# A change to a kernel

A Trainium2 kernel in Tile. Each change is traced through the code before it is run; then its result is given, and at the end why.

## The inputs

From the reference program:

~~~python
D_MODEL = 1024
BATCH = 1
SEQ = 1024
DEPTH = 1
DEC_BATCH = 1
DEC_SEQ = 64
PAST_LEN = 1024
CHUNK = 64
N_PREV_CHUNKS = 8
BAND_PAST = N_PREV_CHUNKS * CHUNK
BAND = BAND_PAST + CHUNK
HEAD_DIM = 64
H_A = 8
H_B = 8
WIDTH_A = H_A * HEAD_DIM
WIDTH_B = H_B * HEAD_DIM
MIX_WIDTH = WIDTH_A + WIDTH_B
IN_COLS = 3 * WIDTH_A + 3 * WIDTH_B + H_B
REL_CLIP = 128
Q_BLOCK = 128
N_MEM = 256
H_M = 4
HEAD_DIM_M = D_MODEL // H_M
D_FF = 2816
CONV_W = 3
EPS = 1e-6
kernel_name = "hybrid_chunk_band_fox_stream_step"
_drawn_inputs = setup_inputs
def setup_inputs(seed: int = 0) -> dict:
    key = jax.random.key(seed)
    ks = jax.random.split(key, 32)
    f32 = jnp.float32
    L = DEPTH
    la = min(BAND_PAST, PAST_LEN)
    def nrm(k, shape, scale=1.0):
        return jax.random.normal(k, shape, f32) * scale
    def gain(k, shape):
        return 1.0 + 0.1 * nrm(k, shape)
    return {
        'x_prompt': nrm(ks[0], (BATCH, SEQ, D_MODEL)),
        'x_sample': nrm(ks[1], (DEC_BATCH, DEC_SEQ, D_MODEL)),
        'cache_a_k': nrm(ks[2], (L, DEC_BATCH, la, H_A, HEAD_DIM)),
        'cache_a_v': nrm(ks[3], (L, DEC_BATCH, la, H_A, HEAD_DIM)),
        'cache_b_k': nrm(ks[4], (L, DEC_BATCH, PAST_LEN, H_B, HEAD_DIM)),
        'cache_b_v': nrm(ks[5], (L, DEC_BATCH, PAST_LEN, H_B, HEAD_DIM)),
        'cache_b_logf': jax.nn.log_sigmoid(3.0 + nrm(ks[6], (L, DEC_BATCH, PAST_LEN, H_B))),
        'cache_mem_k': nrm(ks[7], (L, DEC_BATCH, N_MEM, H_M, HEAD_DIM_M)),
        'cache_mem_v': nrm(ks[8], (L, DEC_BATCH, N_MEM, H_M, HEAD_DIM_M)),
        'state_conv': nrm(ks[9], (L, DEC_BATCH, CONV_W - 1, D_FF)),
        'mem_prompt': nrm(ks[10], (BATCH, N_MEM, D_MODEL)),
        'w_in': nrm(ks[11], (L, D_MODEL, IN_COLS), D_MODEL ** -0.5),
        'b_f': 3.0 + 0.1 * nrm(ks[12], (L, H_B)),
        'g_qa': gain(ks[13], (L, HEAD_DIM)),
        'g_ka': gain(ks[14], (L, HEAD_DIM)),
        'rel_bias': nrm(ks[15], (L, H_A, 2 * REL_CLIP + 1), 0.1),
        'g_qb': gain(ks[16], (L, HEAD_DIM)),
        'g_kb': gain(ks[17], (L, HEAD_DIM)),
        'w_o': nrm(ks[18], (L, MIX_WIDTH, D_MODEL), MIX_WIDTH ** -0.5),
        'g_norm1': gain(ks[19], (L, D_MODEL)),
        'g_norm2': gain(ks[20], (L, D_MODEL)),
        'g_mem': gain(ks[21], (L, D_MODEL)),
        'w_mq': nrm(ks[22], (L, D_MODEL, D_MODEL), D_MODEL ** -0.5),
        'w_mkv': nrm(ks[23], (L, D_MODEL, 2 * D_MODEL), D_MODEL ** -0.5),
        'g_mq': gain(ks[24], (L, HEAD_DIM_M)),
        'g_mk': gain(ks[25], (L, HEAD_DIM_M)),
        'w_mo': nrm(ks[26], (L, D_MODEL, D_MODEL), D_MODEL ** -0.5),
        'g_norm3': gain(ks[27], (L, D_MODEL)),
        'w_up': nrm(ks[28], (L, D_MODEL, 2 * D_FF), D_MODEL ** -0.5),
        'w_conv': nrm(ks[29], (L, CONV_W, D_FF), CONV_W ** -0.5),
        'b_conv': nrm(ks[30], (L, D_FF), 0.02),
        'w_down': nrm(ks[31], (L, D_FF, D_MODEL), D_FF ** -0.5),
    }
def setup_inputs(seed=0):
    import zlib
    import numpy as np
    out = dict(_drawn_inputs(seed))
    spreads = {}
    factors = {'cache_b_logf': 2.864,
     'g_qa': 7.228,
     'rel_bias': 8.0,
     'g_norm2': 4.99,
     'g_mq': 4.36,
     'b_conv': 5.477}
    for name, (base, spread) in spreads.items():
        noise = np.random.default_rng([zlib.crc32(name.encode()), seed]).standard_normal(out[name].shape)
        drawn = base * np.exp(spread * noise) if base else spread * noise
        out[name] = __import__('jax').numpy.asarray(drawn.astype(out[name].dtype))
    for name, factor in factors.items():
        out[name] = (out[name] * factor).astype(out[name].dtype)
    return out
~~~

## The kernel

This version passes the check below. Parts that the changes do not touch are left out, as marked.

~~~python
from contextlib import ExitStack
import concourse.bass as bass
import concourse.tile as tile
from concourse import mybir
from concourse._compat import with_exitstack
F32 = mybir.dt.float32
F32R = mybir.dt.float32r
ACT = mybir.ActivationFunctionType
ALU = mybir.AluOpType
AX = mybir.AxisListType
PSUM = bass.MemoryType.PSUM
DRAM = bass.MemoryType.DRAM
P = 128
T = 1024
S = 64
N = T + S
D = 1024
KT = 8
NT = T // P
NF = 22
# ... lines 21 to 25 left out
STAGE = 10
# ... lines 27 to 32 left out
H, Q = N // 2, N // 4
ROWS = (0, 4, 1, 5, 2, 6, 3, 7)
NG = NF // 2
@with_exitstack
def hybrid_step(ctx: ExitStack, tc: tile.TileContext, i: dict, o: dict):
    nc = tc.nc
    act, dve, pool, pe = nc.scalar, nc.vector, nc.gpsimd, nc.tensor
    def f32(ap):
        return ap.bitcast(F32)
    act.preload_act_table_set("natural_log_exp_and_others")
    const = ctx.enter_context(tc.tile_pool(name="const", bufs=1, side="left"))
    dram = ctx.enter_context(tc.tile_pool(name="dram", bufs=1, space=DRAM))
    ident = const.tile([P, P], F32, name="ident")
    pool.memset(ident, 0.0)
    pool.affine_select(out=ident, in_=ident, compare_op=ALU.not_equal, fill=1.0, base=0,
                       pattern=[[-1, P]], channel_multiplier=1)
    gcol = const.tile([P, 4, KT], F32, name="gcol")
    mhalf = const.tile([P, 4], F32, name="mhalf")
    dve.memset(mhalf, -0.5)
    gk = const.tile([P, 2, 64], F32, name="gk")
# ... lines 53 to 59 stand in the diff
    negs = dram.tile([8, N], F32, name="negs")
    def rsq(pl, ms, out, n, rows=P):
        y = pl.tile([rows, n], F32, name="rsq_y", bufs=3)
        a = pl.tile([rows, n], F32, name="rsq_a", bufs=3)
        act.activation(y, ms, ACT.Ln)
        act.activation(y, y, ACT.Exp, scale=-0.5)
# ... lines 66 to 68 left out
    small = ctx.enter_context(tc.tile_pool(name="small", bufs=1, side="left"))
    rstd1 = small.tile([P, 9], F32, name="rstd1")
    eps1 = small.tile([P, 9], F32, name="eps1")
# ... lines 72 to 83 left out
    wk = right.enter_context(tc.tile_pool(name="wk", bufs=1, side="right"))
    heads = ExitStack()
    wa = heads.enter_context(tc.tile_pool(name="wa", bufs=1, side="right"))
    def bank(tag):
        return ps.tile([P, 512], F32, name=tag, bufs=1 if tag in ("tq", "O") else 2)
    left = ExitStack()
    xp = left.enter_context(tc.tile_pool(name="xp", bufs=1, side="left"))
    weights = ExitStack()
    wp = weights.enter_context(tc.tile_pool(name="wp", bufs=1, side="left"))
    def quarter_tile(part, name, dt=F32R):
# ... lines 94 to 100 left out
        raw = wp.tile([P, 392], F32, name="wraw", bufs=4)
        nc.sync.dma_start(raw[:, :nw], i["w0"][k] if p == 0 else i["w1"][p - 1, k])
        return raw
    def split_w(p, k, raw):
        nw = 392 if p == 0 else 384
        hi = wp.tile([P, 392], F32R, name="whi", bufs=12)
        lo = wp.tile([P, 392], F32R, name="wlo", bufs=12)
# ... lines 108 to 112 left out
        act.activation(hi, raw, ACT.Copy, scale=gcol[:, 0, k:k + 1])
# ... lines 114 to 123 left out
    def load_stats(t):
        rows = P if t < NT else S
        xn = xns[t] = wk.tile([P, N], F32, name="s", bufs=4)
        nc.sync.dma_start(xn[:rows, :D], i["xn"][t * P:t * P + rows])
    def stats(t):
        rows = P if t < NT else S
# ... lines 130 to 139 left out
    def load_x(c, z):
        if c < 4:
            raw = f32(wk.tile([P, 4, 2, P], F32R, name=("pth", "ptl")[z], bufs=2)).rearrange("p k a t -> p k (a t)")
            nc.sync.dma_start(raw, i["xT"][4 * z:4 * z + 4, :, c * 256:c * 256 + 256].rearrange("k p t -> p k t"))
        else:
            raw = wk.tile([P, N], F32, name="s", bufs=4)[:, :KT * S].rearrange("p (k t) -> p k t", k=KT)
            nc.sync.dma_start(raw, i["xT"][:, :, T:N].rearrange("k p t -> p k t"))
        return raw
# ... lines 148 to 152 left out
    def columns(c, z, raw):
        return [lambda k=k: split_col(c, k, raw[:, k % 4]) for k in range(4 * z, 4 * z + 4)]
# ... lines 155 to 157 left out
        def split():
            act.copy(xs[:, :, 0], raw)
            dve.tensor_tensor(xs[:, :, 1], raw, f32(xs[:, :, 0]), op=ALU.subtract)
# ... lines 161 to 165 left out
    for _ in range(WARM):
# ... lines 167 to 183 left out
    for kind in range(2):
        nc.sync.dma_start(gk[:, kind], i["gqk"][kind, 1:2].broadcast_to([P, 64]))
    xraws = {2: [load_x(2, z) for z in range(2)]}
    load_rows(0)
    ramp = [len(nc.cur_bb.bb.instructions)]
    quad = [bank(tag) for tag in ("tq", "O", "PT", "PT")]
    wt = []
    def square(k):
        raw, total = quads[k // 2][:, k % 2], quads[0][:, 0]
        act.activation(raw, raw, ACT.Square, scale=1.0 / 32)
# ... lines 194 to 197 left out
    def stats4():
        st = bank("pj")[:, :8].rearrange("p (t z) -> p t z", z=2)
        for t in range(4):
            pe.matmul(st[:, t], quads[0][:, 0, t * P:t * P + P], two, start=True, stop=True)
        ms = wk.tile([P, 9], F32, name="ms1", bufs=2)
        dve.tensor_scalar(ms[:, :4], st[:, :, 0], EPS, None, op0=ALU.add)
        rsq(wk, ms[:, :4], rstd1[:, 0:4], 4)
        dve.tensor_scalar(eps1[:, 0:4], ms[:, :4], EPS, None, op0=ALU.mult)
    TERMS = ((0, 0), (1, 0), (0, 1))
    for k in range(KT):
        wt.append(split_w(0, k, wraws[k]))
# ... lines 209 to 212 left out
        if k < KT - 1:
            for a, b in TERMS:
                for t in range(4):
# ... lines 216 to 228 stand in the diff
            self.kl = wa.tile([P, 2, 256], F32R, name="kl", bufs=5)
            self.v = wa.tile([P, 2, 2, 2, 64], F32R, name="v", bufs=5)
            self.q = None
    groups = {}
    def squares(src, rows):
        sq = wk.tile([P, 256], F32, name="sq", bufs=2)
        act.activation(sq[:rows], src, ACT.Square, scale=0.125)
        return sq
    def qk_norm(p, sq, raw, eps_ap, rows, stored=True):
        kind = p // 4
        m = wa.tile([P, 4], F32, name="m", bufs=3)
        r = wa.tile([P, 4], F32, name="r", bufs=3)
        dve.tensor_reduce(m[:rows], sq[:rows].rearrange("p (h d) -> p h d", h=4), axis=AX.X, op=ALU.add)
        qk = wa.tile([P, 4, 2, 64], F32, name="qk", bufs=2)
        if kind == 0:
            pool.tensor_scalar(m[:rows], m[:rows], eps_ap, 1.0, op0=ALU.add, op1=ALU.mult)
            pool.tensor_tensor(r[:rows], m[:rows], mhalf[:rows, 0:4], op=ALU.pow)
            pool.tensor_tensor(qk[:rows], raw[:rows, :256].rearrange("p (h o d) -> p h o d", h=4, o=1).broadcast_to([rows, 4, 2, 64]),
                               r[:rows].rearrange("p (h o d) -> p h o d", o=1, d=1).broadcast_to([rows, 4, 2, 64]), op=ALU.mult)
        else:
            dve.tensor_scalar(m[:rows], m[:rows], eps_ap, None, op0=ALU.add)
            pool.tensor_tensor(r[:rows], m[:rows], mhalf[:rows, 0:4], op=ALU.pow)
            for h in range(4):
                pool.tensor_scalar(qk[:rows, h],
                                   raw[:rows, h * 64:(h + 1) * 64].rearrange("p (o d) -> p o d", o=1).broadcast_to([rows, 2, 64]),
                                   r[:rows, h:h + 1], 1.0, op0=ALU.mult, op1=ALU.mult)
        if not stored:
            return qk, None
        ko = wa.tile([P, 2, 64], F32, name="ko", bufs=2)
        pool.tensor_tensor(ko[:rows], qk[:rows, 2:4].rearrange("p h a d -> p (h a d)")[:, 64:192].rearrange("p (h d) -> p h d", h=2),
                           gk[:rows, kind:kind + 1].broadcast_to([rows, 2, 64]), op=ALU.mult)
        return qk, ko.rearrange("p h d -> p (h d)")
    def gained(*items, at_once=False):
        for n, (hi, lo, src, g, rows) in enumerate(items):
# ... lines 263 to 278 left out
    def place(main, subs):
        for n, f in enumerate(main):
# ... lines 281 to 284 left out
    def products(p, t):
        nw = 392 if p == 0 else 384
        pj = bank("pj")
        def one(n):
# ... lines 289 to 301 stand in the diff
            dve.scalar_tensor_tensor(flog[:, t], pj[:, 384:392], rstd1[:, t:t + 1], bfb, op0=ALU.mult, op1=ALU.add)
# ... lines 303 to 309 stand in the diff
            tq = bank("tq").rearrange("p (a b) -> p a b", a=4)
            if g.q is None:
                g.q = wa.tile([P, 2, 256], F32R, name="q", bufs=2)
            for h in range(4):
                pe.transpose(tq[:, h], qk[:, h].rearrange("p a d -> p (a d)"), ident)
            c = slice(j * P, j * P + P)
            kind = p // 4
            gained((g.kh[:, :, c], g.kl[:, :, c], tq[:, 2:4], gd[:, kind, 1:2], ALL),
                   (g.q[:, :, c], g.q[64:, :, c], tq[:, 0:2], gd[:, kind, 0:1], LOWER), at_once=p == 0 and t < 4)
            vflat = vf.rearrange("p h d -> p (h d)")
            cols = slice((p % 4) * P, (p % 4) * P + P)
            if p >= 4:
                nc.sync.dma_start(o["bk"][t * P:(t + 1) * P, cols], kflat)
                nc.sync.dma_start(o["bv"][t * P:(t + 1) * P, cols], vflat)
            elif t >= 4:
                nc.sync.dma_start(o["ak"][(t - 4) * P:(t - 3) * P, cols], kflat)
                nc.sync.dma_start(o["av"][(t - 4) * P:(t - 3) * P, cols], vflat)
        return norm, turn
    def proj_sample(p, subs):
        nw = 392 if p == 0 else 384
        pj = bank("pj")
# ... lines 331 to 336 left out
        sq = squares(sm[:, 0:256], S)
        vf = wa.tile([P, 2, 64], F32, name="vf", bufs=2)
        act.activation(vf[:S].rearrange("p h d -> p (h d)"), sm[:, 256:384], ACT.Copy, scale=rstd1[:S, 8:9])
        if p == 0:
            dve.scalar_tensor_tensor(flog[:S, 8], sm[:, 384:392], rstd1[:S, 8:9], bfb[:S], op0=ALU.mult, op1=ALU.add)
        qk = ko = None
        def norm():
            nonlocal qk, ko
            qk, ko = qk_norm(p, sq, sm, eps1[:S, 8:9], S)
        def store():
            vflat = vf[:S].rearrange("p h d -> p (h d)")
            cols = slice((p % 4) * P, (p % 4) * P + P)
# ... lines 349 to 355 stand in the diff
        fl = flog.rearrange("p t h -> p (t h)")
        z = wa.tile([P, 72], F32, name="fz")
        u = wa.tile([P, 72], F32, name="fu")
        c = wa.tile([P, 72], F32, name="fc")
        lf = wa.tile([P, 9, 8], F32, name="lf")
        ls = wa.tile([8, S], F32, name="ls")
        lt = cs = None
        def logs():
            act.activation(z, fl, ACT.Abs)
            act.activation(z, z, ACT.Exp, scale=-1.0)
            dve.tensor_scalar(u, z, 1.0, None, op0=ALU.add)
            dve.scalar_tensor_tensor(c, u, -1.0, z, op0=ALU.add, op1=ALU.subtract)
# ... lines 368 to 412 left out
    def load_bias(p):
        for h in range(2):
            if p < 4:
                t = wa.tile([P, T], F32, name="bias", bufs=2)[:, :640]
                head = 2 * p + h
                dve.memset(t[0:64, 576:640], NEG)
                dve.memset(t[64:128, 0:64], NEG)
                nc.sync.dma_start(t[0:64, 0:576], toeplitz(head, 576))
                nc.sync.dma_start(t[64:128, 64:640], toeplitz(head, 576))
            else:
                t = wa.tile([P, T], F32, name="bias", bufs=2)
                head = 2 * (p - 4) + h
                nc.sync.dma_start(t, negc[head:head + 1].broadcast_to([P, T]))
            bias[p, h] = t
# ... lines 427 to 451 left out
            sp = ps.tile([P, 2, 512], F32, name="S", bufs=1).rearrange("p a b -> p (a b)")
# ... lines 453 to 470 left out
        def values(self):
            (a0, a1), (b0, b1) = self.window(0), self.window(1)
            blocks = list(range(a0, b1 + 1))
            self.full = [b for b in blocks if b0 <= b <= a1]
            self.last = blocks[-1]
            self.pts = {}
            r = []
            chunks = [blocks[c:c + 4] for c in range(0, len(blocks), 4)]
            for n, ch in enumerate(chunks):
                r += [lambda ch=ch: self.turn(ch, 0), lambda ch=ch: self.turn(ch, 1)]
                if n:
                    r.append(lambda ch=chunks[n - 1]: self.sum(ch))
            return r + [lambda ch=chunks[-1]: self.sum(ch)]
# ... lines 484 to 524 left out
    todo, late, turns, ends, extra, held = [], [], [], [], [], []
    def substeps(slow=False):
# ... lines 527 to 532 left out
        first = held[:]
# ... lines 534 to 538 left out
    def norms(*ts):
        return [lambda t=t: stats(t) for t in ts] + [lambda: stats_end(ts[0], ts[-1] + 1)]
    def scale_gain():
# ... lines 542 to 545 left out
        raw = raw_of["m", z] = quarter_tile(QUARTERS[z], "mraw", F32)
        nc.sync.dma_start(raw, i["memT"][4 * z:4 * z + 4].rearrange("k p t -> p k t"))
    def split_mem(k):
        z, raw = k // 4, raw_of["m", k // 4]
# ... lines 550 to 553 left out
        raw = raw_of[n, z] = quarter_tile(QUARTERS[z], "mwraw", F32)
        nc.sync.dma_start(raw.rearrange("p k c -> p (k c)"), i["w_mkv"][n, z])
    def split_wm(n, y):
        z, c = y // 2, slice(2 * (y % 2), 2 * (y % 2) + 2)
        if y % 2 == 0:
            wm[n, z] = [quarter_tile(x, f"mw{x}") for x in QUARTERS]
# ... lines 560 to 566 stand in the diff
        for m in range(6 * c, 6 * c + 6):
            k, (a, b) = m // 3, SPLIT[m % 3]
            pe.matmul(mpj[n, t][:, :256], mem[k // 4][a][:, k % 4, t * P:(t + 1) * P], wm[n, k // 4][b][:, k % 4], start=m == 0, stop=m == 3 * KT - 1)
    beside = {2: [lambda z=z: load_mem(z) for z in range(2)], 4: [lambda z=z: load_wm(0, z) for z in range(2)],
              6: [lambda z=z: load_wm(1, z) for z in range(2)], 7: [lambda y=y: split_wm(0, y) for y in range(4)]}
    for z in range(2):
        beside.setdefault(4 + z, []).extend(lambda k=k: split_mem(k) for k in range(4 * z, 4 * z + 4))
    forgetting = []
    units = [Attn(0, g, h) for g in range(4) for h in range(2)]
# ... lines 576 to 582 stand in the diff
        return [lambda: norm_of[t]()]
    def R(t):
        return [lambda: turn_of[t]()]
    def U(n, j):
        return [lambda: units[n].score(j)]
    def V(n):
        units[n].s = {}
        return units[n].values()
    xraw3 = [None, None]
    def load_x3(z):
        xraw3[z] = load_x(3, z)
    def split_x3(z):
        return [lambda k=k: split_col(3, k, xraw3[z][:, k % 4]) for k in range(4 * z, 4 * z + 4)]
# ... lines 596 to 608 stand in the diff
            wt = nextw
        nextw, rawq = [], []
        if p:
            load_bias(p)
        for t in range(NT):
            if p == 0 and t < 4:
                continue
# ... lines 616 to 630 left out
            pj, main = products(p, t)
# ... lines 632 to 666 left out
    kvs, stores, waiting = {}, [], []
    def flush(n):
        while len(waiting) > n:
            waiting.pop(0)()
    def mem_end(n, t):
        pj = mpj.pop((n, t))[:, :256]
        if n == 7:
            kv = wk.tile([P, 256], F32, name="sq", bufs=2)
# ... lines 675 to 678 left out
        cols = slice((n % 4) * 256, (n % 4 + 1) * 256)
        if n < 4:
            ms = mp.tile([P, 1], F32, name="mms", bufs=2)
            r = mp.tile([P, 1], F32, name="mr", bufs=2)
            sq = wk.tile([P, 256], F32, name="sq", bufs=2)
# ... lines 684 to 687 left out
            waiting.append(lambda: nc.sync.dma_start(o["mk"][rows_, cols], kv))
        else:
# ... lines 690 to 695 left out
            else:
                waiting.append(store)
    def mem_turn(n, t):
        kv = kvs.pop((n, t))
        if n < 4:
            tq = bank("PT").rearrange("p (a b) -> p a b", a=4)
            for c in range(2):
                pe.transpose(tq[:, c], kv[:, c * P:(c + 1) * P], ident)
            kt = mp.tile([P, 2, P], F32, name="kt", bufs=3)
            dve.tensor_copy(kt, tq[:, 0:2])
            waiting.append(lambda: nc.sync.dma_start(kmd[n].rearrange("d p t -> p d t")[:, :, t * P:(t + 1) * P], kt))
    class Sample:
        def __init__(self, p):
            self.p = p
            self.ctx = 512 if p < 4 else T
            self.nc = self.ctx // 512
            self.ck, self.cv = (i["cak"], i["cav"]) if p < 4 else (i["cbk"], i["cbv"])
        def load(self):
# ... lines 714 to 729 stand in the diff
            p, n = self.p, self.ctx + S
            b = self.s = wk.tile([P, N], F32, name="s", bufs=4)
            for h in range(2):
                r = slice(h * S, h * S + S)
                if p < 4:
                    nc.sync.dma_start(b[r, :n], toeplitz(2 * p + h, n))
                else:
                    nc.sync.dma_start(b[r, :n], negs[2 * (p - 4) + h:2 * (p - 4) + h + 1].broadcast_to([S, n]))
# ... lines 738 to 748 stand in the diff
                r = slice(h * S, h * S + S)
                act.activation(self.z[r, h], tq[r, 0, :S], ACT.Copy, scale=gd[r, p // 4, 0:1])
            dve.tensor_scalar(self.kn, tq[:, 1, :S], gd[:, p // 4, 1:2], None, op0=ALU.mult)
            if p >= 4:
                b = self.s
                pool.tensor_scalar(b, b, stok[:, p - 4:p - 3], 1.0, op0=ALU.add, op1=ALU.mult)
                for h in range(2):
                    r = slice(h * S, h * S + S)
                    pool.affine_select(out=b[r, T:N], in_=b[r, T:N], compare_op=ALU.is_ge, fill=NEG, base=0,
# ... lines 758 to 761 left out
            sp = ps.tile([P, 2, 512], F32, name="S", bufs=1)
# ... lines 763 to 779 left out
        def turn(self, c):
            if c == 0:
                self.pt = {}
            last = c == self.nc
# ... lines 784 to 793 left out
        def sum(self, c):
            last = c == self.nc
# ... lines 796 to 807 left out
        def out(self):
            tq = bank("PT").rearrange("p (a b) -> p a b", a=4)
# ... lines 810 to 813 left out
    line = []
# ... lines 815 to 843 left out
    ahead = [[samples[0].load], [samples[1].load], [samples[0].load_bias, samples[2].load], [samples[0].prep]]
    for n, f in zip(LEFT, ahead):
        step(n, substeps() + f)
    assert not (todo or late or turns or ends)
    heads.close()
    rest = ExitStack()
    mq = rest.enter_context(tc.tile_pool(name="mq", bufs=1, side="right"))
    smix = mq.tile([P, 8, S], F32, name="smix")
    zeroed[False] = zeros(mq)
    late_left, mixes = ExitStack(), ExitStack()
    stream = None
# ... lines 855 to 861 stand in the diff
                nc.sync.dma_start(raw, srcs[self.n + len(self.raws)])
                self.raws.append(raw)
        def upto(self, n):
            while self.n < min(n, len(srcs)):
                raw = self.raws.pop(0)
                hi = self.pl.tile([P, 4, P], F32R, name="hi", bufs=4)
                lo = self.pl.tile([P, 4, P], F32R, name="lo", bufs=4)
                act.copy(hi, raw)
                (dve if self.n >= 48 else pool).tensor_tensor(lo, raw, f32(hi), op=ALU.subtract)
                self.tiles[self.n] = hi, lo
                self.n += 1
                self.fetch()
        def done(self, j):
            self.tiles.pop(j)
            self.upto(j + 5)
    def gemm(out, j, x, chunk, end, apart=False):
# ... lines 878 to 889 left out
        def __init__(self, j, x, c, end, tag="pj", apart=False):
# ... lines 891 to 897 left out
    first = [Product(2 * m, mixr, c, c == 2, apart=c == 0) for m, c in ((0, 0), (0, 1))]
    def parts(pl, name):
        return [[pl.tile([P, N + 4], F32R, name=f"{name}{x}{k}")[:, :N] for k in range(KT)] for x in range(2)]
    def open_left():
        nonlocal stream
        left.close()
        stream = Stream(late_left.enter_context(tc.tile_pool(name="wr", bufs=1, side="left")))
        x = late_left.enter_context(tc.tile_pool(name="x0", bufs=1, side="left")).tile([P, 384], F32, name="x0")
# ... lines 906 to 916 stand in the diff
        def split_mix(n):
            k, c = place_of(n)
# ... lines 919 to 937 stand in the diff
            ha, split, early_x = open_left()
            left_at = x
        cur = samples[x] if x < len(samples) else None
        nxt = samples[x + 1] if x + 1 < len(samples) else None
        if nxt:
# ... lines 943 to 948 stand in the diff
        if nxt:
            fin = [nxt.prep]
        subs = new[:1] + old[:2] + new[1:] + old[2:-1] + fin[:1] + old[-1:] + fin[1:]
        main = line[:PER[x]]
        del line[:PER[x]]
        if ha and x == left_at:
            pieces = first[0].pieces
            subs = new[:1] + old[:2] + split[0][:1] + new[1:] + split[0][1:2]
            subs += [lambda: stream.upto(1)] + old[2:-1] + split[0][2:4] + [lambda: stream.upto(2)]
            subs += [pieces[0], split[0][4], pieces[1], split[0][5]] + old[-1:] + [pieces[2], split[0][6], pieces[3], split[0][7]]
        elif ha:
# ... lines 960 to 977 left out
    pl = ctx.enter_context(tc.tile_pool(name="pl", bufs=1, side="right"))
# ... lines 979 to 982 left out
    BUFS = {"qhi": 2, "qlo": 2, "kvraw": 2, "s": 3}
    def tmp(tag, shape):
        if tag in ("vSh", "vSl"):
            return pl.tile([P, 2, Q], F32R, name=tag)[:, :, :shape[2]]
        return pl.tile(shape, F32R, name=tag, bufs=BUFS.get(tag, 1))
    def row(tag, n=384):
        shape = [P, 2, 384] if tag in ("qhi", "qlo", "sq", "pth", "ptl") else [P, 2, Q if tag in ("vSh", "vSl") else 256]
# ... lines 990 to 995 left out
    def project(j, x, order, firsts, res, out, nxt, gi, accs, after):
        acc = [row(tag) for tag in accs]
        for n, (m, c) in enumerate(order):
# ... lines 999 to 1013 left out
            hi, lo = (nxt[z][m][:, c0:c0 + cn] for z in range(2))
# ... lines 1015 to 1018 left out
            else:
                sq = row("qlo", cn)
# ... lines 1021 to 1035 left out
    for n, g in enumerate(project(0, mixr, ORDER, first, i["xT"], x1d, h2, 1, ("kSh", "kSl", "vSh"), after_o)):
        if n > 1:
            place(g.pieces, take())
    gq = hb.tile([P, 2], F32, name="gq")
# ... lines 1040 to 1045 stand in the diff
    def half_row(n, dt=F32R):
        return fp.tile([P, H], dt, name=f"f{n}")[:, :H]
    oT = [[[half_row(8 * p + k) if z == 0 else gp_.tile([P, H], F32R, name=f"g{8 * p + k}")[:, :H] for k in range(KT)] for p in range(2)]
          for z in range(2)]
    kv, kvraw = {}, {}
# ... lines 1051 to 1055 left out
        kvraw[h, what] = f32(tmp("kvraw", [P, 2, 256]))
        nc.sync.dma_start(kvraw[h, what], kv_src(h, what))
    def split_kv(h, what):
        raw = kvraw.pop((h, what))
# ... lines 1060 to 1062 left out
    class Mem:
# ... lines 1064 to 1068 left out
        def query(self):
# ... lines 1070 to 1073 left out
            for d in range(2):
                g = Product(16 + 4 * h + 2 * d, h2, self.c, self.c == 2)
                def end(d=d, g=g):
# ... lines 1077 to 1100 left out
                self.sp = ps.tile([P, 2, 512], F32, name="S", bufs=1)
# ... lines 1102 to 1180 left out
    hr = ctx.enter_context(tc.tile_pool(name="hr", bufs=1, side="right", reuse_waits="tile"))
# ... lines 1182 to 1207 left out
    def two_parts(hi, lo, t, e=None):
        act.copy(hi, t)
        (e or dve).tensor_tensor(lo, t, f32(hi), op=ALU.subtract)
    def gained_parts(m, hi, lo, x):
        act.activation(hi, x, ACT.Copy, scale=g3[m])
        dve.scalar_tensor_tensor(lo, x, g3[m], f32(hi), op0=ALU.mult, op1=ALU.subtract)
    def quarter_of(b, j):
        return h3[b][0][:, j], h3[b][1][:, j]
    last = attending(mems[-1], mems[-2])
# ... lines 1217 to 1228 left out
    for _, f in take():
        f()
    banks.close()
    ps = ctx.enter_context(tc.tile_pool(name="ps2", bufs=1, space=PSUM, reuse_waits="tile"))
# ... lines 1233 to 1249 left out
        act.activation(y, y, ACT.Exp, scale=-0.5)
# ... lines 1251 to 1255 left out
    order = [(n, x) for n in range(NF) for x in ("M1", "M2", "M6", "M5", "M7", "M3", "M4")]
    def stream_place(tag):
        return stream.pl.tile([P, 4, P], F32 if tag == "raw" else F32R, name=tag, bufs=3 if tag == "raw" else 4).rearrange("p k c -> p (k c)")
# ... lines 1259 to 1262 left out
    raws = Slots([lambda: f32(flat("kvraw"))] * 2 + [lambda: stream_place("raw")] * 3 + [lambda x=x: f32(flat(x)) for x in ("vSh", "vSl")])
# ... lines 1264 to 1279 left out
        n, what = order[g]
# ... lines 1281 to 1290 left out
        hi, lo = ops[n, what] = parts_.take()
        two_parts(hi, lo, src)
        if what in ("M3", "M7", "M4"):
# ... lines 1294 to 1297 left out
        if what in ("M1", "M2", "M3", "M5"):
# ... lines 1299 to 1321 left out
            t = t12[j] = f32(pl.tile([P, 2, Q], F32R, name=("vSh", "vSl")[j % 2])).rearrange("p a b -> p (a b)")
# ... lines 1323 to 1349 left out
    gr = late_left.enter_context(tc.tile_pool(name="gr", bufs=1, side="left", reuse_waits="tile"))
# ... lines 1351 to 1370 left out
    def add(out, w, t, op=ALU.add):
        dve.tensor_tensor(halves(out), both(w), halves(t), op=op)
# ... lines 1373 to 1424 left out
        if what in ("M1", "M5", "M6"):
# ... lines 1426 to 1442 left out
    for g, (n, what) in enumerate(order):
# ... lines 1444 to 1468 left out
        if what in LOADS_B:
# ... lines 1470 to 1474 left out
    raws = Slots([lambda: f32(flat("kvraw"))] * 2 + [lambda: stream_place("raw")] * 3)
# ... lines 1476 to 1501 left out
        what, f = steps[s]
        S = sums[f]
# ... lines 1504 to 1515 left out
        what, f = steps[s]
        S = sums[f]
        a = summed[s]
        b11, b12, b21, b22_ = (acts[b][f] for b in ("B11", "B12", "B21", "B22"))
        left = {"M2": "A12", "M1": "A11", "M3": "A12", "M7": "A22", "M4": "A22"}.get(what)
        left = a[left] if left else S
# ... lines 1522 to 1544 left out
        if what in ("M1", "M6", "M7", "M4"):
# ... lines 1546 to 1568 left out
    for s, (what, f) in enumerate(steps):
# ... lines 1570 to 1585 left out
        for m in range(4):
            two = [(x, z) for x in ((s,) if f < NG - 2 else (s, s + 1)) for z in range(2)]
            for x, z in sorted(two, key=lambda v: v[1]) if m == 3 and what == "M4" else two:
                la, ra = down_ops[x]
                first, final = steps[x][1] == 0, steps[x][1] == NG - 1
# ... lines 1591 to 1596 left out
        for x in ((s,) if f < NG - 2 else (s, s + 1)):
            la, ra = down_ops.pop(x)
# ... lines 1599 to 1603 left out
            sum_down(s + 4)
            load_a()
        for _ in range(len(later[what]) and 1):
# ... lines 1607 to 1624 stand in the diff
}
def _pack(x):
    import numpy as np
    a = {k: np.asarray(v) for k, v in x.items()}
# ... lines 1629 to 1631 left out
    parts = []
# ... lines 1633 to 1678 left out
    return tuple(np.ascontiguousarray(v) for v in out)
# ... lines 1680 to 1690 left out
    for name, shape in _OUTS.items():
# ... lines 1692 to 1696 left out
~~~

## The check

Each version is built for the chip and then run in the instruction-level simulator with its race detector on. The run must end, and the outputs must be finite and agree with the reference within bounds. A version can fail by a data race, a semaphore race, a deadlock, NaN or inf, wrong values, a read of memory that it has not written, or a refusal by the build. The simulator fills memory that was never written with NaN and refuses most reads of bytes that still belong to an earlier tile. Tile gives a tile its slot at its first write; tiles of one tag take their slots in the order in which the code first writes them, while other ready work may be reordered; a deadlock over slots is found when the kernel is built. The race detector takes semaphore waits and drains, with what follows from them, as order. Queue order serves between TensorE's matmuls and transposes, except in the row-tile case below; on another engine it does not order a compute instruction's write after an earlier compute instruction's read, whatever the distance. It also counts as data races, when nothing orders them, two engines on one PSUM bank and 32-partition quadrant, reads included; two matmuls from different row tiles of one tiling mode into one bank and quadrant; and two Pool instructions in which different Q7 cores both read or both write the same 16 partitions, the cores being counted from each operand's start partition. A wait on an engine's compute instruction covers its earlier compute instructions. Most reads of SBUF or PSUM bytes last written under another tensor's name are refused, padding included.

## Change 1, to the kernel above

~~~diff
--- before.py
+++ after.py
@@ -53,7 +53,7 @@
     gd = const.tile([P, 2, 2], F32, name="gd")
     bfb = const.tile([P, 8], F32, name="bfb")
     mixd = dram.tile([8, P, T], F32, name="mixd")
-    sqk = dram.tile([8, S, 512], F32, name="sqk")
+    sqk = dram.tile([8, S, 256], F32, name="sqk")
     sv = dram.tile([8, S, P], F32, name="sv")
     rows = dram.tile([8, S, 769], F32, name="rows")
     negc = dram.tile([8, T], F32, name="negc")
@@ -216,13 +216,15 @@
                     quad_mm(k, t, a, b)
     for k in range(4, KT):
         square(k)
-    for z in range(2):
-        for f in columns(2, z, xraws[2][z]):
-            f()
+    for f in columns(2, 0, xraws[2][0]):
+        f()
     for t in range(4):
         for a, b in TERMS:
             quad_mm(KT - 1, t, a, b)
-    stats4()
+        if t == 0:
+            stats4()
+    for f in columns(2, 1, xraws[2][1]):
+        f()
     class Group:
         def __init__(self):
             self.kh = wa.tile([P, 2, 256], F32R, name="kh", bufs=5)
@@ -289,13 +291,33 @@
             k, (a, b) = n // 3, SPLIT[n % 3]
             pe.matmul(pj[:, :nw], x_part(a, k, t * P, P), wt[k][b][:, :nw], start=n == 0, stop=n == 3 * KT - 1)
         return pj, pieces(3 * KT, 3, one)
-    def proj(p, t, pj):
+    sq4, raw4, r8 = [], [], {}
+    def quad_norm(n):
+        if not n:
+            for x in (sq4, raw4):
+                x.append(wk.tile([P, N], F32, name="s", bufs=4)[:, :1024].rearrange("p (t c) -> p t c", t=4))
+        for t in range(2 * n, 2 * n + 2):
+            act.activation(sq4[0][:, t], quad[t][:, 0:256], ACT.Square, scale=0.125)
+            act.copy(raw4[0][:, t], quad[t][:, 0:256])
+        m = wa.tile([P, 2, 4], F32, name="m8", bufs=2)
+        r = r8[n] = wa.tile([P, 2, 4], F32, name="r8", bufs=2)
+        c = slice(2 * n, 2 * n + 2)
+        dve.tensor_reduce(m.rearrange("p t h -> p (t h)"), sq4[0][:, c].rearrange("p t (h d) -> p (t h) d", h=4), axis=AX.X, op=ALU.add)
+        dve.tensor_tensor(m, m, eps1[:, c].rearrange("p (t o) -> p t o", o=1).broadcast_to([P, 2, 4]), op=ALU.add)
+        pool.tensor_tensor(r, m, mhalf[:, 0:4].rearrange("p (o h) -> p o h", o=1).broadcast_to([P, 2, 4]), op=ALU.pow)
+    def quad_qk(t):
+        qk = wa.tile([P, 4, 2, 64], F32, name="qk", bufs=2)
+        pool.tensor_tensor(qk, raw4[0][:, t].rearrange("p (h o d) -> p h o d", h=4, o=1).broadcast_to([P, 4, 2, 64]),
+                           r8[t // 2][:, t % 2].rearrange("p (h o d) -> p h o d", o=1, d=1).broadcast_to([P, 4, 2, 64]), op=ALU.mult)
+        return qk, None
+    def proj(p, t, pj, first=False):
         g = groups.get((p, t // 2)) or Group()
         groups[p, t // 2] = g
         j = t % 2
-        raw = wa.tile([P, 256], F32, name="qkraw", bufs=2)
-        act.copy(raw, pj[:, 0:256])
-        sq = squares(pj[:, 0:256], P)
+        if not first:
+            raw = wa.tile([P, 256], F32, name="qkraw", bufs=2)
+            act.copy(raw, pj[:, 0:256])
+            sq = squares(pj[:, 0:256], P)
         vf = wa.tile([P, 2, 64], F32, name="vf", bufs=2)
         act.activation(vf.rearrange("p h d -> p (h d)"), pj[:, 256:384], ACT.Copy, scale=rstd1[:, t:t + 1])
         if p == 0:
@@ -303,7 +325,7 @@
         qk = kflat = None
         def norm():
             nonlocal qk, kflat
-            qk, kflat = qk_norm(p, sq, raw, eps1[:, t:t + 1], P, p >= 4 or t >= 4)
+            qk, kflat = quad_qk(t) if first else qk_norm(p, sq, raw, eps1[:, t:t + 1], P, p >= 4 or t >= 4)
             dve.tensor_copy(g.v[:, j, :, 0], vf)
             dve.tensor_tensor(g.v[:, j, :, 1], vf, f32(g.v[:, j, :, 0]), op=ALU.subtract)
         def turn():
@@ -349,7 +371,7 @@
             kout, vo, r0 = (o["ak"], o["av"], 512) if p < 4 else (o["bk"], o["bv"], T)
             nc.sync.dma_start(kout[r0:r0 + S, cols], ko[:S])
             nc.sync.dma_start(vo[r0:r0 + S, cols], vflat)
-            nc.sync.dma_start(sqk[p], qk[:S].rearrange("p h a d -> p (h a d)"))
+            nc.sync.dma_start(sqk[p].rearrange("t (h d) -> t h d", h=4), qk[:S, :, 0])
             nc.sync.dma_start(sv[p], vflat)
         return norm, store
     def forget():
@@ -560,7 +582,7 @@
         hi, lo = (t[:, c] for t in wm[n, z])
         raw = raw_of[n, z][:, c]
         act.copy(hi, raw)
-        (dve if y % 2 else pool).tensor_tensor(lo, raw, f32(hi), op=ALU.subtract)
+        (dve if n or y % 2 else pool).tensor_tensor(lo, raw, f32(hi), op=ALU.subtract)
     def mem_piece(n, t, c):
         if c == 0:
             mpj[n, t] = bank("pj")
@@ -576,7 +598,7 @@
     mains, norm_of, turn_of = {}, {}, {}
     def evict(t):
         pj = quad[t] if t < 4 else mains[t]
-        norm_of[t], turn_of[t] = proj(0, t, pj)
+        norm_of[t], turn_of[t] = proj(0, t, pj, t < 4)
     def E(t):
         return [lambda: evict(t)]
     def Z(t):
@@ -596,13 +618,17 @@
     xsraw = []
     def split_xs():
         return [lambda n=n: sample_columns(xsraw[0])[n]() for n in range(2)]
+    def QA(n):
+        return [lambda: quad_norm(n)]
+    def L(t):
+        return [lambda: load_stats(t)]
     opening = {
-        4: E(0) + [scale_gain, lambda: load_bias(0)] + E(1) + Z(0) + [lambda: load_x3(0), lambda: load_x3(1)] + E(2) + Z(1) + E(3)
-           + [lambda: load_stats(4), lambda: load_stats(5)] + R(0),
-        5: Z(2) + U(0, 0) + R(1) + norms(4, 5) + Z(3) + U(0, 1) + split_x3(0) + E(4) + U(1, 0),
-        6: split_x3(1) + R(2) + U(1, 1) + V(0) + [lambda: load_stats(6)] + Z(4) + R(3) + U(2, 0) + E(5) + norms(6),
-        7: V(1) + [lambda: load_stats(7), lambda: xsraw.append(load_x(4, 0))] + U(2, 1) + Z(5) + R(4) + norms(7) + U(3, 0) + E(6) + split_xs(),
-        8: V(2) + U(3, 1) + Z(6) + R(5) + U(4, 0) + E(7) + V(3) + U(4, 1) + norms(8) + R(6)}
+        4: QA(0) + E(0) + E(1) + [scale_gain, lambda: load_bias(0)] + Z(0) + QA(1) + Z(1) + [lambda: load_x3(0), lambda: load_x3(1)]
+           + E(2) + E(3) + R(0) + L(4),
+        5: R(1) + U(0, 0) + Z(2) + Z(3) + U(0, 1) + L(5) + split_x3(0) + R(2) + norms(4, 5) + E(4) + U(1, 0),
+        6: split_x3(1) + R(3) + V(0) + U(1, 1) + Z(4) + L(6) + U(2, 0) + E(5) + norms(6),
+        7: V(1) + L(7) + [lambda: xsraw.append(load_x(4, 0))] + U(2, 1) + R(4) + Z(5) + norms(7) + U(3, 0) + E(6) + split_xs(),
+        8: V(2) + U(3, 1) + R(5) + Z(6) + U(4, 0) + E(7) + V(3) + U(4, 1) + norms(8) + R(6)}
     units[4].s = {}
     for p, np_ in zip(PAIRS, PAIRS[1:] + (None,)):
         if p:
@@ -714,16 +740,16 @@
             p = self.p
             self.early = SAMPLES.index(p) < 4
             self.pl = mp if self.early else mq
-            self.qd = self.pl.tile([S, 4, P], F32, name="sqd", bufs=2)
+            self.qd = self.pl.tile([S, 4, 64], F32, name="sqd", bufs=3 if self.early else 4)
             nc.sync.dma_start(self.qd.rearrange("t h d -> t (h d)"), sqk[p])
-            self.vraw = self.pl.tile([S, 2, 64], F32, name="svn", bufs=2)
+            self.vraw = self.pl.tile([S, 2, 64], F32, name="svn", bufs=3 if self.early else 4)
             nc.sync.dma_start(self.vraw.rearrange("t h d -> t (h d)"), sv[p])
-            self.k = self.pl.tile([P, self.ctx], F32, name="kraw", bufs=3)
+            self.k = self.pl.tile([P, self.ctx], F32, name="kraw", bufs=3 if self.early else 4)
             for h in range(2):
                 nc.sync.dma_start(self.k[h * S:h * S + S], self.ck[2 * (p % 4) + h, 0:S])
             self.v = []
             for c in range(self.nc):
-                raw = self.pl.tile([P, 4, 2, 64], F32, name="vraw", bufs=6 if self.early else 3)
+                raw = self.pl.tile([P, 4, 2, 64], F32, name="vraw", bufs=6 if self.early else 4)
                 self.loaded = nc.sync.dma_start(raw.rearrange("p k h d -> p (k h d)"), self.cv[p % 4, c])
                 self.v.append(raw)
         def load_bias(self):
@@ -738,11 +764,8 @@
         def prep(self):
             p = self.p
             tq = bank("tq").rearrange("p (a b) -> p a b", a=4)
-            heads = self.qd.rearrange("t (x h) (a d) -> t x h a d", x=2, a=2)
             for x in range(2):
-                self.pair = self.pl.tile([S, 2, 64], F32, name="pair", bufs=2)
-                pool.tensor_copy(self.pair, heads[:, x, :, 0])
-                pe.transpose(tq[:, x, :S], self.pair.rearrange("t h d -> t (h d)"), ident[:S, :S])
+                pe.transpose(tq[:, x, :S], self.qd[:, 2 * x:2 * x + 2].rearrange("t h d -> t (h d)"), ident[:S, :S])
             self.z = zeroed[self.early][SAMPLES.index(p) % 2]
             self.kn = self.pl.tile([P, S], F32, name="skn", bufs=2)
             for h in range(2):
@@ -855,7 +878,7 @@
     srcs = [i[n][m][:, 4 * c:4 * c + 4] for n, ms in (("w_o", range(8)), ("w_mq", range(8)), ("w_mo", ROWS), ("w_mo", ROWS)) for m in ms for c in range(2)]
     class Stream:
         def __init__(self, pl):
-            self.pl, self.raws, self.tiles, self.n = pl, [], {}, 0
+            self.pl, self.raws, self.tiles, self.n = pl, early_raws, {}, 0
         def fetch(self):
             while len(self.raws) < 3 and self.n + len(self.raws) < len(srcs):
                 raw = self.pl.tile([P, 4, P], F32, name="raw", bufs=3)
@@ -906,11 +929,13 @@
         ha = mixes.enter_context(tc.tile_pool(name="ha", bufs=1, side="left"))
         stage = rest.enter_context(tc.tile_pool(name="stage", bufs=1, side="left"))
         mixr.extend(parts(ha, "a"))
-        raws = {}
+        raws = dict(enumerate(early_mix))
         def place_of(n):
             c0, cn = CHUNKS[n // KT]
             return n % KT, slice(c0, min(c0 + cn, T))
         def load_mix(n):
+            if n < KT:
+                return
             k, c = place_of(n)
             raws[n] = stage.tile([P, 384], F32, name="mraw", bufs=STAGE)[:, :c.stop - c.start]
             nc.sync.dma_start(raws[n], mixd[k][:, c])
@@ -919,19 +944,29 @@
             hi, lo = (mixr[z][k][:, c] for z in range(2))
             act.copy(hi, raws[n])
             dve.tensor_tensor(lo, raws[n], f32(hi), op=ALU.subtract)
-            if n + STAGE < 3 * KT:
+            if KT <= n and n + STAGE < 3 * KT:
                 load_mix(n + STAGE)
         with tc.issue_after(samples[-1].loaded.ins):
-            for n in range(4):
+            for n in range(KT, KT + STAGE // 2):
                 load_mix(n)
             stream.fetch()
-            for n in range(4, STAGE):
+            for n in range(KT + STAGE // 2, KT + STAGE):
                 load_mix(n)
         nc.sync.dma_start(x, i["xT"][0, :, 0:384])
         assert not waiting
         for f in stores:
             f()
         return ha, [[lambda n=c * KT + k: split_mix(n) for k in range(KT)] for c in range(3)], x
+    early_mix, early_raws = [], []
+    def load_early(n):
+        if n < 2:
+            raw = mq.tile([P, 4, P], F32, name="oraw", bufs=3)
+            nc.sync.dma_start(raw, srcs[n])
+            early_raws.append(raw)
+        for k in range(4 * n, 4 * n + 4):
+            raw = mq.tile([P, 384], F32, name="omix", bufs=KT)
+            nc.sync.dma_start(raw, mixd[k][:, 0:384])
+            early_mix.append(raw)
     old, ha = [], None
     for x in range(len(samples) + 1):
         if not line and ha is None:
@@ -943,6 +978,8 @@
             nxt.load_bias()
         if x + 3 < len(samples):
             samples[x + 3].load()
+        if x in (5, 6):
+            load_early(x - 5)
         new, fin = [], []
         if cur:
             new = [cur.score]
@@ -1040,6 +1077,7 @@
     nc.sync.dma_start(gq, i["g_mq"])
     dve.tensor_scalar(gq, gq, 1.0 / 16, None, op0=ALU.mult)
     mixes.close()
+    arranged = len(nc.cur_bb.bb.instructions)
     halves_ = ExitStack()
     fp = late_left.enter_context(tc.tile_pool(name="fp", bufs=1, side="left", reuse_waits="tile"))
     gp_ = halves_.enter_context(tc.tile_pool(name="gp", bufs=1, side="left", reuse_waits="tile"))
@@ -1607,18 +1645,171 @@
             later[what].pop(0)()
     assert not any(later.values())
     late_left.close()
-    in_order(tc, ramp)
-ORDERED = {"Activation xhi", "Pool xhi", "DVE xlo", "Activation whi", "DVE wlo", "Pool wlo", "SP wraw", "SP rows", "DVE v"}
-def in_order(tc, ramp):
-    last = {}
-    for n, ins in enumerate(list(tc.nc.cur_bb.bb.instructions)):
-        engine = str(ins.engine).split(".")[-1]
-        if ins.outs and engine in last:
-            out = getattr(ins.outs[0], "bass_ap", None)
-            if n < ramp[engine != "SP"] or out is not None and f"{engine} {out.tensor.name.rpartition('_')[0]}" in ORDERED:
-                tc.add_manual_dep(ins, last[engine], mybir.DependencyInfo(
-                    mybir.DependencyClass.NoSync, mybir.DependencyReason.DATA), reason="order")
-        last[engine] = ins.name
+    arrange(tc, arranged)
+ENGINES = ("PE", "DVE", "Activation", "Pool", "SP")
+def arrange(tc, end):
+    import heapq
+    signal = 0.125
+    nodes, owner, made, touched, opened, closed = [], {}, {}, {}, {}, []
+    writer, readers, group = {}, {}, {}
+    setter = select = None
+    held, slots = [], {}
+    def cells(t, offset, dims, dram):
+        row = 1
+        for m in t.shape[1:]:
+            row *= m
+        part, first = (0, offset) if dram else divmod(offset, row)
+        starts, inner, run = [first], dims if dram else dims[1:], 1
+        if inner and inner[-1][0] == 1:
+            run, inner = inner[-1][1], inner[:-1]
+        for s, m in inner:
+            if s:
+                starts = [q + s * x for q in starts for x in range(m)]
+        if bass.MemoryType.PSUM in str(t.space):
+            return {(t.name, 0, c) for q in starts for c in range(q // 512, (q + run - 1) // 512 + 1)}
+        grain = 64 if dram else 1 if row <= 128 else 8
+        parts = (0,) if dram else range(part // 32, (part + dims[0][1] - 1) // 32 + 1)
+        return {(t.name, h, c) for h in parts for q in starts for c in range(q // grain, (q + run - 1) // grain + 1)}
+    def cost(ins, engine, kind, cols, size):
+        if engine == "PE":
+            if getattr(ins, "is_transpose", False):
+                return 0.107, 0.35
+            if ins.ins[0].bass_ap.dtype == F32:
+                return max(0.214, cols * 0.00179), max(0.214, cols * 0.00179) + 0.2
+            return max(0.107, cols * 0.000455), max(0.107, cols * 0.000455) + 0.16
+        if engine == "SP":
+            return 0.55, 2.3 + size / 300e3
+        if engine == "Activation":
+            o = 0.03 + 0.00096 * cols if kind == "InstTensorCopy" else 0.09 + 0.00098 * cols
+            return o + (0.16 if len(ins.outs) > 1 else 0), o + (0.26 if len(ins.outs) > 1 else 0.1)
+        if engine == "DVE":
+            return 0.08 + 0.00102 * cols, 0.16 + 0.00102 * cols
+        if kind == "InstTensorTensor":
+            o = 1.02 if cols <= 8 else 0.28 + 0.0015 * cols
+        else:
+            o = 0.05 if kind == "InstRegisterMove" else 0.26 + 0.00084 * cols
+        return o, o
+    for ins in list(tc.nc.cur_bb.bb.instructions)[:end]:
+        engine, kind = str(ins.engine).split(".")[-1], type(ins).__name__
+        if kind == "BassTilePoolBoundary":
+            what = ins.concise()
+            pool = what.split("pool=")[1].split()[0]
+            if "op=release" in what:
+                if closed and closed[-1] is None:
+                    closed.clear()
+                closed.append(pool)
+            else:
+                opened[pool] = [x for x in closed if x]
+                closed.append(None)
+            continue
+        if engine not in ENGINES or kind == "InstLoadActFuncSet":
+            continue
+        n, before, starts, olds, mine, cols, size, reads, writes = len(nodes), set(), set(), set(), set(), 1, 0, [], []
+        for args, to in ((ins.ins, reads), (ins.outs, writes)):
+            for x in args:
+                ap = getattr(x, "bass_ap", None)
+                if ap is None:
+                    continue
+                t, dims = ap.tensor, [tuple(z) for z in ap.ap]
+                k = 1
+                for _, m in dims[1:]:
+                    k *= m
+                cols = max(cols, k)
+                size = k * dims[0][1] * 4
+                if type(t).__name__ != "Tile":
+                    continue
+                dram = bass.MemoryType.DRAM in str(t.space)
+                (writes if bass.MemoryType.PSUM in str(t.space) else to).append(cells(t, ap.offset, dims, dram))
+                if dram:
+                    continue
+                if t.name not in owner:
+                    line = made.setdefault(t.tag, [])
+                    last = line[-1:]
+                    line.append(t.name)
+                    pool = t.tag.split("_")[-2]
+                    slots.setdefault(t.tag, [0.0] * t.tag_meta.bufs)
+                    owner[t.name] = last, [x for q in opened.get(pool, ()) for x in group.get(q, ())] if len(line) <= t.tag_meta.bufs else [], t.tag
+                    group.setdefault(pool, []).append(t.name)
+                starts.update(touched[x][0] for x in owner[t.name][0])
+                olds.update(owner[t.name][1])
+                mine.add(t.name)
+                if touched.setdefault(t.name, [n])[-1] != n:
+                    touched[t.name].append(n)
+        for part in reads + writes:
+            before.update(writer[c] for c in part if c in writer)
+        for part in writes:
+            for c in part:
+                before.update(readers.get(c, ()))
+        for part in writes:
+            for c in part:
+                writer[c], readers[c] = n, []
+        for part in reads:
+            for c in part:
+                readers.setdefault(c, []).append(n)
+        if engine == "Pool":
+            if setter is not None:
+                before.add(setter)
+                setter = None
+            if kind == "InstRegisterMove":
+                before.update(() if select is None else (select,))
+                setter = n
+            elif kind == "InstTensorScalarAffineSelect":
+                select = n
+        before.discard(n)
+        nodes.append((ins, engine, before, starts, *cost(ins, engine, kind, cols, size)))
+        held.append((olds, mine))
+    for n, (x, (olds, _)) in enumerate(zip(nodes, held)):
+        x[2].update(m for t in olds for m in touched[t])
+        x[3].difference_update(x[2] | {n})
+    after, missing, ready = [[] for _ in nodes], [len(x[2]) + len(x[3]) for x in nodes], [0.0] * len(nodes)
+    coming, waiting, free, order = ({e: make() for e in ENGINES} for make in (list, list, float, list))
+    left, over, stuck = {t: len(v) for t, v in touched.items()}, dict.fromkeys(touched, 0.0), {}
+    taken = set()
+    def release(n):
+        for t in held[n][1] - taken:
+            tag = owner[t][2]
+            if not slots[tag]:
+                stuck.setdefault(tag, []).append(n)
+                return
+            ready[n] = max(ready[n], min(slots[tag]))
+        heapq.heappush(coming[nodes[n][1]], (ready[n], n))
+    for n, x in enumerate(nodes):
+        for m in x[2]:
+            after[m].append((n, False))
+        for m in x[3]:
+            after[m].append((n, True))
+    for n, x in enumerate(missing):
+        if not x:
+            release(n)
+    for _ in nodes:
+        start, engine = min((free[e] if waiting[e] or coming[e][0][0] <= free[e] else coming[e][0][0], e)
+                            for e in ENGINES if waiting[e] or coming[e])
+        while coming[engine] and coming[engine][0][0] <= start:
+            heapq.heappush(waiting[engine], heapq.heappop(coming[engine])[1])
+        n = heapq.heappop(waiting[engine])
+        order[engine].append(n)
+        _, _, _, _, busy, done = nodes[n]
+        free[engine] = start + busy
+        for t in held[n][1]:
+            if t not in taken:
+                taken.add(t)
+                slots[owner[t][2]].remove(min(slots[owner[t][2]]))
+            left[t] -= 1
+            over[t] = max(over[t], start + done + signal)
+            if not left[t]:
+                slots[owner[t][2]].append(over[t])
+                for m in stuck.pop(owner[t][2], ()):
+                    release(m)
+        for m, begun in after[n]:
+            same = nodes[m][1] == engine
+            ready[m] = max(ready[m], start + (0 if begun else busy if same and engine == "PE" else done if same and engine != "SP" else done + signal))
+            missing[m] -= 1
+            if not missing[m]:
+                release(m)
+    for line in order.values():
+        for a, b in zip(line, line[1:]):
+            tc.add_manual_dep(nodes[b][0], nodes[a][0].name, mybir.DependencyInfo(
+                mybir.DependencyClass.NoSync, mybir.DependencyReason.DATA), reason="order")
 _OUTS = {
     "yT": (8, 128, 1088), "ak": (576, 512), "av": (576, 512), "bk": (1088, 512), "bv": (1088, 512),
     "logf": (1088, 8), "mk": (256, 1024), "mv": (256, 1024), "conv": (128, 22, 4),
~~~

### Trace

1. Hunks in order.
 - `sqk` goes from [8,S,512] to [8,S,256].
 - `columns(2,1)` moves behind the last quad matmuls; `stats4()` moves inside the `t == 0` trip (bank tag `pj`).
 - New `quad_norm`, `quad_qk`: two `s` tiles in `wk`, tags `m8` and `r8`; `proj` gains `first`.
 - The sample store writes only `qk[:S, :, 0]`.
 - `split_wm` moves a subtraction from Pool to DVE for n > 0.
 - `opening` is reordered.
 - `Sample.load`: `sqd` is [S,4,64], more bufs; `prep` drops `pair` and transposes `qd` directly.
 - `Stream.raws`, `raws` of the mix and `load_mix` start from early tiles; new tags `oraw`, `omix` in `mq`.
 - `arranged` marks an instruction index; `in_order` gives way to `arrange`, NoSync edges along each engine.

2. `sqk` layout. The writer is `sqk[p].rearrange("t (h d) -> t h d", h=4)` from `qk[:S, :, 0]`, shape [64,4,64], 256 values per row. The reader fills `qd` [64,4,64] flattened to 256. Before, `pair` held `heads[:, x, :, 0]`, heads 2x and 2x+1, first copy. Now `self.qd[:, 2 * x:2 * x + 2]` flattens to [64,128], the same order. Both dtypes are F32, the identity is [:64,:64], and the output is `tq[:, x, :S]`. The PE reads SBUF and writes PSUM, so it is legal, and the DMA writes `qd` under its own name first. Closed.

3. `stats4` early. Do its inputs exist after trip t=0? All `square(k)` up to 7 stand before that loop. It reads `quads[0][:, 0]`, and the quad matmuls write banks `tq`, `O`, `PT`, `PT`, while statistics go to `pj`. Each `st[:, t]` is one matmul with start and stop, so clearing the bits of the bank loses no partial sum, which agrees with the Trainium skill's PSUM page: clearing removes bits, not data. `columns(2,1)` still precedes any product of tiles 4 and 5. Closed.

4. `quad_norm` numbers. For n=0, t=0,1: Square with scale 0.125 gives x²/64; the reduction of [P,8,64] yields [P,8] into `m`. Adding `eps1[:, 0:2]` broadcast to [P,2,4] and the Pool power with `mhalf` -0.5 matches `qk_norm`. The merge `(t h)` is regular, since 256 = 4·64. For n=1 the columns are 2:4. ACT reads PSUM; Pool reads only SBUF (`m`, `mhalf`, `raw4`, `r8`), as the Trainium skill's PSUM page requires. `eps1[:, 0:4]` comes from `stats4`. `[:, :1024]` fits N=1088. `first` leaves `sq` and `raw` unset, and only the other arm of the conditional reads them. Closed.

5. Slots in the new opening.
 - `s`, 4 bufs: `sq4`, `raw4`, L(4) and the score tile of U(0,0) fill four. U(0,1) needs `sq4`, last read in QA(1) in entry 4. L(5) needs `raw4`, last read in Z(3) in entry 5. `load_x(4,0)` follows `norms(4, 5)`. L(5) stands after QA(1) and Z(3).
 - `vf`, 2: E(0), E(1), Z(0), Z(1), E(2), E(3), then Z(2), Z(3) before E(4). E(6) follows R(4), and E(7) follows R(5).
 - `qk`, 2: Z(2) and Z(3) come after R(0) and R(1); Z(4) comes after R(2) and R(3); Z(6) after R(5).
 - `qkraw`, 2: E(4), E(5), then Z(4) before E(6).
 - Bank `tq`: quad[0] is read by QA(0) and E(0), both before R(0). `PT`: quad[2], quad[3] are read by QA(1), E(2), E(3), before V(0). `O`: quad[1] by QA(0) and E(1).
 - `rstd1` column 4 or 5 comes from `norms(4, 5)` before E(4), column 6 before E(6), column 7 before E(7).
 - Scores: U(0,1) follows R(1), U(2,0) follows R(2) and R(3), U(4,0) follows R(5). V(0) merely moves ahead of U(1,1).
 No circular slot demand appears.

6. Early tiles. Can `open_left` run before both `load_early` calls? In the branch `x == left_at` the list `subs` omits `fin`, which would lose `nxt.prep`, so `nxt` is None there and x ≥ 7. The calls at x=5 and 6 precede it. `early_mix` then has 8 entries and `early_raws` two. `omix` has 8 slots, `oraw` 3 for 2 tiles. `mixd` comes from prompt attention, and `assert not (todo or late or turns or ends)` stands before this loop; its DRAM tile is tracked by Tile. Chunk 0 is taken as 384 columns, which agrees with `x0` and the 384-wide `mraw`; `CHUNKS` itself is left out.

7. Counts of the mix. n = 0..7 come from `early_mix`. The opening loads 8..12, then 13..17, ten `mraw` slots. `split_mix(8)` reads raws[8] and then loads 18; `split_mix(13)` loads 23; n=14 gives 24, not below 24. All of 8..23 are loaded. The stream starts with 2 raws, `fetch` adds srcs[2], and after one pop n=1, two remain and srcs[3] follows. No source is skipped.

8. Space. `mq` gains 6144 (`oraw`) + 12288 (`omix`) + 2048 (`kraw`) + 2048 (`vraw`) + 1024 (`svn`), less 1024 (`pair`). That is about 22 KiB, on the side where `wa` was closed; many tags are left out, so no total can be formed. This stays a residual risk.

9. `arrange`: does reordering break data safety? Its edges are NoSync and lie along one engine; Tile still derives the waits for the accesses, so the edges add no race by themselves. The possible failure is a cycle with an edge Tile has.
 - Data: `cells` collects reads and writes per 32-partition quadrant, PSUM reads count as writes on a bank, and reads wait for the last writer.
 - Slots: `starts` keeps first touches of a tag in code order, and `release` holds an instruction until a slot of that tag is returned by the last touch. A slot released in the model but used after `end` would need a tile first written before `end` against a later use of its holder, which program order already excludes.
 - Pools: `olds` makes the first `bufs` tiles of a tag wait for every touch in just-closed pools.
 - Fill registers: the next Pool instruction after a `InstRegisterMove` waits for it, and the next move waits for the last select, so a fill is not overtaken if each select has its own move.
 The heap picks the lowest ready index, so the result follows a finishing simulated run.

10. One edge is not modelled: `tc.issue_after(samples[-1].loaded.ins)`. Could SP place a `mraw` or `raw` load before that load? Those tiles lie in pools opened after `left.close()`, so `olds` holds them until every touch of the left pools ends, and SP takes the lower index whenever both are ready. An inversion needs sample 7's value slot to free later than all left work. With `vraw` raised to 4 that load comes earlier than before. The lines of `line` are left out, so this remains possible but is not shown.

11. `split_wm` on DVE reads `raw` and `hi` and writes `lo`, all SBUF: legal, and only an engine changes.

12. Weighing: values, shapes and slot orders close. The riskiest new access is the early read of `mixd` into `omix`, closed by the assertion before `heads.close()`. The residual doubt lies in a cycle between arranged orders and unmodelled edges, then in space. A pass is forecast.

Verdict before the run: it passes the check (chance of passing: 66 in 100).

### Result

The version deadlocked.

~~~text
DeadlockException: Deadlock detected!
Tile kSh_11478 (needed by I-11480, InstTensorCopy from kernel.py::1099) is waiting for a slot of tag 'kSh' (without tag= or offset=, a tile's tag is its name) of pool 'pl' (bufs=1); all of that tag's slots are held by kSh_10356.
Tile vSh_11608 (needed by I-11610, InstTensorCopy from kernel.py::1099) is waiting for a slot of tag 'vSh' (without tag= or offset=, a tile's tag is its name) of pool 'pl' (bufs=1); all of that tag's slots are held by vSh_10358.
Tile kvraw_11482 (needed by I-11483, InstDMACopy from kernel.py::1095) is waiting for a slot of tag 'kvraw' (without tag= or offset=, a tile's tag is its name) of pool 'pl' (bufs=2); all of that tag's slots are held by kvraw_11320, kvraw_11404.
Tile hi_11190 (needed by I-11192, InstTensorCopy from kernel.py::892) is waiting for a slot of tag 'hi' (without tag= or offset=, a tile's tag is its name) of pool 'wr' (bufs=4); all of that tag's slots are held by hi_10955, hi_10973, hi_11069, hi_11087.
Tile raw_11194 (needed by I-11195, InstDMACopy from kernel.py::885) is waiting for a slot of tag 'raw' (without tag= or offset=, a tile's tag is its name) of pool 'wr' (bufs=3); all of that tag's slots are held by raw_10977, raw_11073, raw_11091.
If the tiles on a line above must be live at the same time, raise bufs= for their tag or give some of them another tag.
  line 1884, in kernel: with _tile.TileContext(nc) as tc:
~~~

## Trying a fix

The message blocks `hi_11190` on four unfinished `hi` tiles. `done(j)` calls `upto(j + 5)`, so tile j+4 is written after product j in the code; the `kSh` and `vSh` lines likely follow, because the accumulators 10356 and 10358 never finish. In `arrange`, `left` counts touches only below `arranged`. A stream tile split before that mark for matmuls behind it therefore returns its slot after its split. The model can then place `hi_11190` on that slot, ahead of work which the older tiles' matmuls need; the NoSync chain on Activation fixes this impossible order. Step 9 named such a slot but wrongly ruled it out. The repair tried here keeps a slot taken whenever its tile is touched behind the mark. Moving `arranged` would merely shift the boundary; counting there covers `hi`, `lo`, `raw` and every other tag.

~~~diff
--- before.py
+++ after.py
@@ -1765,4 +1765,12 @@
     coming, waiting, free, order = ({e: make() for e in ENGINES} for make in (list, list, float, list))
     left, over, stuck = {t: len(v) for t, v in touched.items()}, dict.fromkeys(touched, 0.0), {}
+    for ins in list(tc.nc.cur_bb.bb.instructions)[end:]:
+        if str(ins.engine).split(".")[-1] not in ENGINES:
+            continue
+        for args in (getattr(ins, "ins", ()), getattr(ins, "outs", ())):
+            for x in args:
+                ap = getattr(x, "bass_ap", None)
+                if ap is not None and ap.tensor.name in left:
+                    left[ap.tensor.name] += 1
     taken = set()
     def release(n):
~~~

A tile used behind the mark now never returns its slot in the model, so `hi_11190` must wait for a tile whose matmuls all stand before it, as in the real allocation. The new risk is a tag whose slots all stay taken while a tile before the mark still needs one; the model would then stop on an empty `min`. The stream's code order gives no such case. Edges left unmodelled, as in step 10, could still hide a second deadlock. A pass is more likely than not. Chance of passing: 75 in 100.

The patched version passed the check.

The run confirms that the uses behind the mark were the missing count. It does not show which edges closed the cycle, and the patched version was not run on a chip. The patch cures the fault and takes back no part of the change. The link to the `kSh` and `vSh` lines was a guess at left-out lines. The calls of `done(j)` are left out too, so that `hi_11190` is written before the mark and behind the matmuls of product j is inferred. `for _ in nodes:` still supposes that each instruction gets a slot.

## Why change 1 failed

A slot in the model may go to a later tile only after its tile's last use in the whole program, since Tile releases a slot after all accesses to the tile, and a NoSync edge fixes an engine's order as firmly as any other. A slot handed on earlier in the model is no deadlock by itself; it becomes one where the slot that Tile must wait for depends on work that the fixed order puts behind the later tile's writer. Before the change `in_order` tied an instruction only to the one before it in the code on its engine, so no edge could put a later tile's writer ahead of work that stands earlier in the code on that engine.

On a chip. The build stops while the instructions are being ordered, so no program exists and nothing reaches a chip.

The trace in hindsight. Step 9 went wrong. It raised the exact case, "A slot released in the model but used after `end`", and dismissed it with "which program order already excludes". Program order lets the later tile have some slot in time; it does not make it the slot of a tile that is still to be read. The model knew no such difference, because its count of uses ended at the cut.

The printed code showed the risk. `arranged` is taken after `mixes.close()`, while `stream` stays in use, and `upto(j + 5)` splits tiles ahead of the products that read them. A tile straddling the cut was thus to be expected.

Step 9's closing sentence, that the result follows "a finishing simulated run", gives no assurance: the simulation finishes on slots that Tile has not freed. Step 12's "slot orders close" rests on the same dismissal and is false. Step 10 looked for an edge missing from the model, at `tc.issue_after`; the patched version leaves that place alone and passes.

To carry over. When a change adds its own scheduler over a prefix of the instructions and fixes engine order from it, check that a slot counts as free only after the tile's last use in the whole program, including uses after the cut.
